# A change to a kernel

A Trainium2 kernel in Tile for eight cores. Each change is traced through the code before it is run; then its result is given, and at the end why.

## The inputs

From the reference program:

~~~python
D_MODEL = 1024
BATCH = 1
SEQ = 256
DEPTH = 2
HEAD_DIM = 64
NSA_HEADS = 8
NSA_KV_GROUPS = 2
NSA_CMP_BLOCK = 32
NSA_CMP_STRIDE = 16
NSA_CMP_HIDDEN = 128
NSA_SEL_BLOCK = 64
NSA_TOP_N = 16
NSA_WINDOW = 512
MOBA_HEADS = 8
MOBA_BLOCK = 256
MOBA_TOP_K = 3
GLA_HEADS = 4
GLA_DK = D_MODEL // (2 * GLA_HEADS)
GLA_DV = D_MODEL // GLA_HEADS
GLA_GATE_RANK = 16
GLA_TAU = 16.0
GLA_CHUNK = 64
Q_BLOCK = 32
LN_EPS = 1e-5
DEEPNORM_ALPHA = (2.0 * DEPTH) ** 0.25
DEEPNORM_BETA = (8.0 * DEPTH) ** -0.25
NEG = -1e30
FORCE_BONUS = 1e4
NSA_W = NSA_HEADS * HEAD_DIM
NSA_KV_W = NSA_KV_GROUPS * HEAD_DIM
MOBA_W = MOBA_HEADS * HEAD_DIM
MIX_W = NSA_W + MOBA_W
EVEN_SPLITS = (NSA_W, 6 * NSA_KV_W, 3 * NSA_HEADS, NSA_W, MOBA_W, MOBA_W, MOBA_W, MOBA_W)
EVEN_IN = sum(EVEN_SPLITS)
ODD_SPLITS = (GLA_HEADS * GLA_DK, GLA_HEADS * GLA_DK, GLA_HEADS * GLA_DV, GLA_GATE_RANK, GLA_HEADS * GLA_DV)
ODD_IN = sum(ODD_SPLITS)
kernel_name = "nsa_moba_gla_deepnorm_hybrid"
def setup_float32(seed: int = 0) -> dict:
    key = jax.random.key(0)
    ks = jax.random.split(key, 16)
    NE = (DEPTH + 1) // 2
    NO = DEPTH // 2
    f32 = jnp.float32
    def nrm(k, shape, scale):
        return jax.random.normal(k, shape, f32) * scale
    L, hd, HID = NSA_CMP_BLOCK, HEAD_DIM, NSA_CMP_HIDDEN
    return {
        "x": jax.random.normal(ks[0], (BATCH, SEQ, D_MODEL), f32),
        "ev_w_in": nrm(ks[1], (NE, D_MODEL, EVEN_IN), D_MODEL ** -0.5),
        "ev_cmp_pos": nrm(ks[2], (NE, 2, L, hd), 0.02),
        "ev_cmp_w1": nrm(ks[3], (NE, 2, L * hd, HID), (L * hd) ** -0.5),
        "ev_cmp_b1": nrm(ks[4], (NE, 2, HID), 0.01),
        "ev_cmp_w2": nrm(ks[5], (NE, 2, HID, hd), HID ** -0.5),
        "ev_w_out": nrm(ks[6], (NE, MIX_W, D_MODEL), DEEPNORM_BETA * MIX_W ** -0.5),
        "ev_ln_g": 1.0 + nrm(ks[7], (NE, D_MODEL), 0.01),
        "ev_ln_b": nrm(ks[8], (NE, D_MODEL), 0.01),
        "od_w_in": nrm(ks[9], (NO, D_MODEL, ODD_IN), D_MODEL ** -0.5),
        "od_gate_w2": nrm(ks[10], (NO, GLA_GATE_RANK, GLA_HEADS * GLA_DK), GLA_GATE_RANK ** -0.5),
        "od_gate_b": nrm(ks[11], (NO, GLA_HEADS * GLA_DK), 0.1),
        "od_gn_g": 1.0 + nrm(ks[12], (NO, GLA_HEADS * GLA_DV), 0.01),
        "od_w_out": nrm(ks[13], (NO, GLA_HEADS * GLA_DV, D_MODEL), DEEPNORM_BETA * (GLA_HEADS * GLA_DV) ** -0.5),
        "od_ln_g": 1.0 + nrm(ks[14], (NO, D_MODEL), 0.01),
        "od_ln_b": nrm(ks[15], (NO, D_MODEL), 0.01),
    }
def setup_float32(seed=0):
    import zlib
    import numpy as np
    out = dict(_drawn_inputs(seed))
    spreads = {}
    factors = {'ev_cmp_pos': 31.076,
     'ev_cmp_b1': 60.023,
     'ev_ln_g': 15.048,
     'ev_ln_b': 33.942,
     'od_gate_w2': 2.695,
     'od_gate_b': 6.244,
     'od_gn_g': 200.0,
     'od_ln_g': 189.898,
     'od_ln_b': 189.284}
    for name, (base, spread) in spreads.items():
        noise = np.random.default_rng([zlib.crc32(name.encode()), seed]).standard_normal(out[name].shape)
        drawn = base * np.exp(spread * noise) if base else spread * noise
        out[name] = __import__('jax').numpy.asarray(drawn.astype(out[name].dtype))
    for name, factor in factors.items():
        out[name] = (out[name] * factor).astype(out[name].dtype)
    return out
def setup_inputs():
    return {k: jnp.asarray(v).astype(jnp.bfloat16) for k, v in setup_float32(0).items()}
~~~

## The kernel

This version passes the check below.

~~~python
import numpy as np
import ml_dtypes
from concourse import mybir
import concourse.bass as bass
BF = mybir.dt.bfloat16
F32 = mybir.dt.float32
ACTF = mybir.ActivationFunctionType
ALU = mybir.AluOpType
AX = mybir.AxisListType
GROUPS = [list(range(8))]
ET = mybir.EngineType
ALPHA = float(4.0 ** 0.25)
AL_HI = float(ml_dtypes.bfloat16(ALPHA))
AL_LO = float(ml_dtypes.bfloat16(ALPHA - AL_HI))
EPS = 1e-5
NEG = -1e30
def input_shard_spec():
    return {}
def _consts():
    bf = ml_dtypes.bfloat16
    p = np.arange(128)
    ident = np.eye(128, dtype=np.float32)
    dm = np.zeros((128, 416), np.float32)
    q, k = p[:, None], p[None, :]
    dm[:, 128:256] = k - (q + 128)
    dm[:, 0:128] = dm[:, 256:384] = np.where(k <= q, k - q, NEG)
    cend = 16 * np.arange(15)[None, :] + 31
    for t in range(2):
        qq = q + 128 * t
        dm[:, 384 + 16 * t:384 + 16 * t + 15] = np.where(cend <= qq, cend - qq, NEG)
    slope = np.stack([ident * 2.0 ** -(c + 1) for c in range(8)])
    cval = np.zeros((128, 2, 15), np.float32)
    for t in range(2):
        cval[:, t] = (cend <= (q + 128 * t))
    s, t = p[:, None], p[None, :]
    T = np.zeros((128, 9, 128), np.float32)
    for li, m in enumerate((64, 32, 16, 8, 4, 2, 1)):
        b0 = (t // (2 * m)) * (2 * m)
        second = (t - b0) >= m
        T[:, li] = np.where(second, (s >= b0 + m) & (s <= t), (s >= t + 1) & (s <= b0 + m - 1))
    T[:, 7] = (s <= t)
    T[:, 8] = (s > t)
    m64 = np.zeros((128, 2, 128), np.float32)
    m64[:, 0] = (s < 64) & (t >= 64)
    m64[:, 1] = ((s // 64) == (t // 64)) & ((s % 64) < 32) & ((t % 64) >= 32)
    md = np.zeros((128, 6, 32), np.float32)
    jl, il = (p % 32)[:, None], np.arange(32)[None, :]
    for li, m in enumerate((16, 8, 4, 2, 1)):
        md[:, li] = ((jl // (2 * m)) == (il // (2 * m))) & ((jl % (2 * m)) < m) & ((il % (2 * m)) >= m)
    md[:, 5] = jl == il
    bmask = ((p // 32)[:, None, None] == np.arange(4)[None, :, None]) * np.ones((1, 1, 32))
    rowm = ((p[:, None] % 32) == (p[None, :] % 32)) / 1024.0
    cb = np.concatenate([ident, dm, cval.reshape(128, -1), np.zeros((128, 2)),
                         m64.reshape(128, -1), md.reshape(128, -1), bmask.reshape(128, -1)], axis=1).astype(bf)
    ct = T.reshape(128, -1).astype(bf)
    eflag = np.stack([np.full((128, 1), float(c % 2), np.float32) for c in range(8)])
    return cb, ct, slope.astype(bf), rowm.astype(np.float32), eflag
def kernel(tc, ins, outs):
    with tc.manual_schedule(engines={ET.PE, ET.Activation, ET.DVE, ET.SP}):
        _body(tc, ins, outs)
def _body(tc, ins, outs):
    nc = tc.nc
    V, S, P, G, SP = nc.vector, nc.scalar, nc.tensor, nc.gpsimd, nc.sync
    cb_np, ct_np, slope_np, rowm_np, eflag_np = _consts()
    cb_d = nc.inline_tensor(cb_np, name="c_cb")
    ct_d = nc.inline_tensor(ct_np, name="c_ct")
    sl_d = nc.inline_tensor(slope_np, name="c_sl")
    rowm_d = nc.inline_tensor(rowm_np, name="c_rowm")
    ef_d = nc.inline_tensor(eflag_np, name="c_ef")
    w0 = ins["ev_w_in"][0].rearrange("(k p) n -> p k n", p=128)
    w1i = ins["od_w_in"][0].rearrange("(k p) n -> p k n", p=128)
    with tc.sbuf_pool(name="sb", bufs=1) as sb, tc.psum_pool(name="ps", bufs=7) as ps, tc.psum_pool(name="psw", bufs=1) as psw:
        def bank(name, dt=F32, parts=128):
            return ps.tile([parts, 512 if dt == F32 else 1024], dt, name=name, tag="bank")
        def T(shape, dt, name):
            return sb.tile(shape, dt, name=name)
        wrm = T([128, 512], BF, "wrm")
        V.memset(wrm[:], 0.0)
        wbank = psw.tile([128, 512], F32, name="wbank")
        def warm(n):
            for _ in range(n):
                P.matmul(wbank[:], lhsT=wrm[:, 0:128], rhs=wrm[:], start=True, stop=True)
        NB = cb_np.shape[1]
        cb = T([128, NB], BF, "cb")
        xs = T([128, 2, 1024], BF, "xs")
        S.dma_start(out=cb[:, 0:128], in_=cb_d[:, 0:128])
        for t in range(2):
            S.dma_start(out=xs[:, t, :], in_=ins["x"][0, 128 * t:128 * t + 128, :])
        S.dma_start(out=cb[:, 128:576], in_=cb_d[:, 128:576])
        pid = SP.partition_id()
        grp = SP.snap(pid // 4)
        ckv = SP.snap((pid % 4) // 2)
        par = SP.snap(pid % 2)
        hd2 = SP.snap(pid // 2)
        S.preload_act_table_set("exp_and_others")
        pid_g = G.partition_id()
        pid_v = V.partition_id()
        par_v = V.snap(pid_v % 2)
        grp_v = V.snap(pid_v // 4)
        par_g = G.snap(pid_g % 2)
        ident = cb[:, 0:128]
        dmask = cb[:, 128:544]
        cval = cb[:, 544:574].rearrange("p (t n) -> p t n", t=2)
        m64 = cb[:, 576:832].rearrange("p (l i) -> p l i", l=2)
        md = cb[:, 832:1024].rearrange("p (l i) -> p l i", l=6)
        bmask = cb[:, 1024:1152].rearrange("p (b i) -> p b i", b=4)
        WA = T([128, 8, 128], BF, "WA")
        WB = T([128, 8, 128], BF, "WB")
        WC = T([128, 8, 128], BF, "WC")
        WV = T([128, 8, 192], BF, "WV")
        WZ = T([128, 8, 128], BF, "WZ")
        W3 = T([128, 8, 3], BF, "W3")
        slI = T([128, 128], BF, "slI")
        cw1 = T([64, 32, 64], BF, "cw1")
        cw2 = T([64, 64], BF, "cw2")
        cpos = T([32, 64], BF, "cpos")
        cb1 = T([64, 1], BF, "cb1")
        def ldw(dst, base, off):
            SP.dma_start(out=dst, in_=w0[:, :, bass.ds(base + off * 64, 64)])
        SP.dma_start(out=WC[:, :, 0:64], in_=w0[:, :, bass.ds(512 + ckv * 128 + grp * 64, 64)])
        ldw(WA[:, :, 0:64], 1816, pid)
        ldw(WA[:, :, 64:128], 0, pid)
        ldw(WB[:, :, 0:64], 2328, pid)
        ldw(WB[:, :, 64:128], 512 + 256, grp)
        SP.dma_start(out=slI[:], in_=sl_d[bass.ds(pid, 1), :, :].rearrange("o p f -> (o p) f"))
        SP.dma_start(out=cpos[:], in_=ins["ev_cmp_pos"][0, bass.ds(ckv, 1), :, :].rearrange("o l d -> (o l) d"))
        SP.dma_start(out=cw1[:], in_=ins["ev_cmp_w1"][0, bass.ds(ckv, 1), :, bass.ds(par * 64, 64)].rearrange("o (l d) h -> d (o l) h", d=64))
        SP.dma_start(out=W3[:], in_=w0[:, :, bass.ds(1280 + pid * 3, 3)])
        ldw(WC[:, :, 64:128], 512 + 512, grp)
        SP.dma_start(out=cb1[:], in_=ins["ev_cmp_b1"][0, bass.ds(ckv, 1), bass.ds(par * 64, 64)].rearrange("o h -> h o"))
        SP.dma_start(out=cw2[:], in_=ins["ev_cmp_w2"][0, bass.ds(ckv, 1), bass.ds(par * 64, 64), :].rearrange("o h d -> (o h) d"))
        ldw(WZ[:, :, 0:64], 1304, pid)
        ldw(WZ[:, :, 64:128], 3352, pid)
        ldw(WV[:, :, 0:64], 2840, pid)
        ldw(WV[:, :, 64:128], 512 + 384, grp)
        cr = T([128, 2, 128], BF, "cr")
        cmine = T([128, 16], BF, "cmine")
        G.memset(cmine[:], 0.0)
        onesr = T([1, 128], BF, "onesr")
        G.memset(onesr[:], 1.0)
        ones_v = T([128, 128], BF, "ones_v")
        G.memset(ones_v[:], 1.0 / 256.0)
        epst = T([128, 1], F32, "epst")
        G.memset(epst[:], EPS)
        for a, val in enumerate((AL_HI, AL_LO)):
            G.tensor_scalar(out=cr[:, a, :], in0=ident, scalar1=val, scalar2=None, op0=ALU.mult)
        wo0 = T([128, 8, 1024], BF, "wo0")
        wo1 = T([128, 8, 1024], BF, "wo1")
        rowm = T([128, 128], F32, "rowm")
        lg = T([128, 2, 2, 256], BF, "lg")
        Wg = T([128, 8, 16], BF, "Wg")
        gw2 = T([16, 128], BF, "gw2")
        gb = T([1, 128], BF, "gb")
        ct = T([128, 9, 128], BF, "ct")
        Wk = T([128, 8, 128], BF, "Wk")
        Wq = T([128, 8, 128], BF, "Wq")
        Wv = T([128, 8, 256], BF, "Wv")
        Wz = T([128, 8, 256], BF, "Wz")
        gnr = T([2, 128], BF, "gnr")
        efl = T([128, 1], F32, "efl")
        def ldlg(L, pre):
            for i, nm in enumerate(("_ln_g", "_ln_b")):
                src = ins[pre + nm][0:1, :].rearrange("o (c n) -> (o c) n", c=4)
                SP.dma_start(out=lg[:, L, i, :], in_=src.unsqueeze(1).to_broadcast([4, 32, 256]))
        def loads_v():
            ldw(WV[:, :, 128:192], 512 + 640, grp)
            SP.dma_start(out=rowm[:], in_=rowm_d[:, :])
            wo0v = ins["ev_w_out"][0].rearrange("(a r p) n -> a p r n", a=2, p=64)
            for q in range(4):
                for a in range(2):
                    SP.dma_start(out=wo0[64 * a:64 * a + 64, 2 * q:2 * q + 2, :], in_=wo0v[a][:, 2 * q:2 * q + 2, :])
            ldlg(0, "ev")
        def loads_2():
            SP.dma_start(out=Wg[:], in_=w1i[:, :, 2048:2064])
            SP.dma_start(out=gw2[:], in_=ins["od_gate_w2"][0, :, bass.ds(hd2 * 128, 128)])
            SP.dma_start(out=gb[:], in_=ins["od_gate_b"][0:1, bass.ds(hd2 * 128, 128)])
            SP.dma_start(out=ct[:], in_=ct_d[:, :].rearrange("p (l t) -> p l t", l=9))
            SP.dma_start(out=gnr[:], in_=ins["od_gn_g"][0:1, bass.ds(hd2 * 256, 256)].rearrange("o (v p) -> (o v) p", p=128))
            SP.dma_start(out=efl[:], in_=ef_d[bass.ds(pid, 1), :, :].rearrange("o p f -> (o p) f"))
            SP.dma_start(out=Wk[:], in_=w1i[:, :, bass.ds(512 + hd2 * 128, 128)])
            SP.dma_start(out=Wq[:], in_=w1i[:, :, bass.ds(hd2 * 128, 128)])
        def loads_3():
            SP.dma_start(out=Wv[:], in_=w1i[:, :, bass.ds(1024 + hd2 * 256, 256)])
            SP.dma_start(out=cb[:, 576:NB], in_=cb_d[:, 576:NB])
            SP.dma_start(out=Wz[:], in_=w1i[:, :, bass.ds(2064 + hd2 * 256, 256)])
            wo1v = ins["od_w_out"][0].rearrange("(k p) n -> p k n", p=128)
            for q in range(4):
                SP.dma_start(out=wo1[:, 2 * q:2 * q + 2, :], in_=wo1v[:, 2 * q:2 * q + 2, :])
            ldlg(1, "od")
        def rsqrt(out, var, tmp, scale=1.0):
            S.activation(out=tmp, in_=var, func=ACTF.Ln, bias=epst[:], scale=scale)
            return S.activation(out=out, in_=tmp, func=ACTF.Exp, scale=-0.5)
        xT = T([128, 8, 256], BF, "xT")
        warm(7)
        for t in range(2):
            for k0_, k1_ in ((0, 5), (5, 8)):
                xp = bank(f"xp{t}{k0_}", BF)
                for k in range(k0_, k1_):
                    P.transpose(xp[:, 128 * (k - k0_):128 * (k - k0_) + 128], xs[:, t, 128 * k:128 * k + 128], ident)
                cp = V.tensor_copy if k0_ == 0 else S.copy
                cp(out=xT[:, k0_:k1_, 128 * t:128 * t + 128], in_=xp[:, 0:128 * (k1_ - k0_)].rearrange("p (k n) -> p k n", n=128))
        xo = T([128, 8, 2, 16], BF, "xo")
        G.tensor_copy(out=xo[:], in_=xT[:].rearrange("p k (e s f) -> p k e s f", e=2, s=8)[:, :, :, bass.ds(pid_g, 1), :].rearrange("p k e s f -> p k e (s f)"))
        KW = T([128, 256], BF, "KW")
        QA = T([128, 256], BF, "QA")
        KA = T([128, 256], BF, "KA")
        CB = T([64, 32, 16], BF, "CB")
        def projT(W, name, lo, hi):
            pt = bank(name)
            for k in range(8):
                P.matmul(pt[lo:hi, 0:256], lhsT=W[:, k, lo:hi], rhs=xT[:, k, :], start=(k == 0), stop=(k == 7))
            return pt
        def qk_bias(br):
            s = bank(f"s{br}")
            P.matmul(s[:, 0:384], lhsT=slI[:], rhs=dmask[:, 0:384], start=True, stop=False)
            return s
        def qk_mm(s, q, kT, r0):
            P.matmul(s[:, 0:128], lhsT=q[r0:r0 + 64, 0:128], rhs=kT[r0:r0 + 64, 0:128], start=False, stop=False)
            P.matmul(s[:, 128:384], lhsT=q[r0:r0 + 64, 128:256], rhs=kT[r0:r0 + 64, :], start=False, stop=True)
        def rowmax(br, s):
            nm = T([128, 2], F32, f"nm{br}")
            V.tensor_reduce(out=nm[:, 0:1], in_=s[:, 0:128], axis=AX.X, op=ALU.max, negate=True)
            V.tensor_reduce(out=nm[:, 1:2], in_=s[:, 128:384], axis=AX.X, op=ALU.max, negate=True)
            return nm
        def exps(br, s, nm):
            pr = T([128, 3, 128], BF, f"pr{br}")
            sm = T([128, 2], F32, f"sm{br}")
            S.activation(out=pr[:, 0, :], in_=s[:, 0:128], func=ACTF.Exp, bias=nm[:, 0:1], accum_out=sm[:, 0:1])
            S.activation(out=pr[:, 1:3, :].rearrange("p a b -> p (a b)"), in_=s[:, 128:384], func=ACTF.Exp, bias=nm[:, 1:2], accum_out=sm[:, 1:2])
            return pr, sm
        def probs(br, s):
            return exps(br, s, rowmax(br, s))
        def scale_p(br, pr, sm, gate):
            rc = T([128, 2], F32, f"rc{br}")
            V.reciprocal(out=rc[:], in_=sm[:])
            for t, sl in ((0, slice(0, 1)), (1, slice(1, 3))):
                V.tensor_scalar(out=pr[:, sl, :], in0=pr[:, sl, :], scalar1=rc[:, t:t + 1], scalar2=gate(t), op0=ALU.mult, op1=ALU.mult)
        def flip(br, pr):
            tp = bank(f"tp{br}", BF)
            for b in range(3):
                P.transpose(tp[:, 128 * b:128 * b + 128], pr[:, b, :], ident)
            return tp
        def flipped(br, tp, copy):
            pT = T([128, 3, 128], BF, f"pT{br}")
            copy(out=pT[:].rearrange("p a b -> p (a b)"), in_=tp[:, 0:384])
            return pT
        pc = projT(WC, "pc", 0, 64)
        cin = pc[0:64, 0:256]
        cwin = bass.AP(tensor=cin.tensor, offset=cin.offset, ap=[list(cin.ap[0]), [1, 32], [16, 15]])
        V.tensor_copy(out=CB[:, :, 0:15], in_=cwin)
        pA = projT(WA, "pA", 0, 128)
        V.tensor_scalar(out=QA[:], in0=pA[:, 0:256], scalar1=0.125, scalar2=None, op0=ALU.mult)
        warm(1)
        s_m = qk_bias("m")
        s_s = qk_bias("s")
        pB = projT(WB, "pB", 0, 128)
        pp = bank("pp", BF)
        P.transpose(pp[0:64, 0:32], cpos[:], ident[0:32, 0:32])
        S.copy(out=KA[:], in_=pB[:, 0:256])
        V.tensor_copy(out=CB[:, :, 15:16], in_=pp[0:64, 0:32].rearrange("p (l o) -> p l o", o=1))
        warm(1)
        qk_mm(s_m, QA, KA, 0)
        qk_mm(s_s, QA, KA, 64)
        hp = bank("hp")
        for l in range(32):
            P.matmul(hp[0:64, 0:16], lhsT=cw1[:, l, :], rhs=CB[:, l, :], start=(l == 0), stop=(l == 31))
        prm, smm = probs("m", s_m)
        nms = rowmax("s", s_s)
        hb = T([64, 2], F32, "hb")
        V.tensor_tensor(out=hb[:, 0:1], in0=hp[0:64, 15:16], in1=cb1[:], op=ALU.add)
        V.tensor_scalar(out=hb[:, 1:2], in0=hb[:, 0:1], scalar1=0.5, scalar2=None, op0=ALU.mult)
        he = T([64, 15], F32, "he")
        S.activation(out=he[:], in_=hp[0:64, 0:15], func=ACTF.Tanh, bias=hb[:, 1:2], scale=0.5)
        ht = T([64, 15], F32, "ht")
        V.tensor_scalar(out=ht[:], in0=hp[0:64, 0:15], scalar1=hb[:, 0:1], scalar2=0.5, op0=ALU.add, op1=ALU.mult)
        V.memset(WV[0:1, 0, 128:129], 0.0)
        loads_v()
        g3 = bank("g3")
        g3v = g3[:, 0:6].rearrange("p (t n) -> p t n", t=2)
        for t in range(2):
            for k in range(8):
                P.matmul(g3v[:, t, :], lhsT=xT[:, k, 128 * t:128 * t + 128], rhs=W3[:, k, :], start=(k == 0), stop=(k == 7))
        pw = projT(WC, "pw", 64, 128)
        gq = T([128, 2, 3], F32, "gq")
        S.activation(out=gq[:], in_=g3v, func=ACTF.Tanh, scale=0.5)
        prs, sms = exps("s", s_s, nms)
        hh = T([64, 15], BF, "hh")
        V.scalar_tensor_tensor(out=hh[:], in0=he[:], scalar=1.0, in1=ht[:], op0=ALU.add, op1=ALU.mult)
        s_w = qk_bias("w")
        kp = bank("kp")
        P.matmul(kp[64:128, 0:15], lhsT=cw2[:], rhs=hh[:], start=True, stop=True)
        scale_p("m", prm, smm, lambda t: 0.5)
        V.tensor_copy(out=cmine[64:128, 0:15], in_=kp[64:128, 0:15])
        call = T([128, 8, 16], BF, "call")
        with tc.collective(replica_groups=GROUPS, shared_outs=[call[:]], sems=1) as cc:
            (recv,) = cc.sems
            inc = cc.remote_dma_broadcast_einops(call[:], cmine[:], remote_sem=recv, repeat="R p f -> S p R f")
            cc.wait_inc(recv, inc, acquire=[call[:]])
        V.tensor_copy(out=KW[64:128, :], in_=pw[64:128, 0:256])
        V.tensor_scalar(out=gq[:], in0=gq[:], scalar1=1.0, scalar2=0.25, op0=ALU.add, op1=ALU.mult)
        cvg = T([128, 2, 15], F32, "cvg")
        for t in range(2):
            G.tensor_scalar(out=cvg[:, t, :], in0=cval[:, t, :], scalar1=gq[:, t, 0:1], scalar2=None, op0=ALU.mult)
        tpm = flip("m", prm)
        pTm = flipped("m", tpm, S.copy)
        qk_mm(s_w, QA, KW, 64)
        scale_p("s", prs, sms, lambda t: gq[:, t, 1:2])
        zt = projT(WZ, "zt", 0, 128)
        tps = flip("s", prs)
        pTs = flipped("s", tps, S.copy)
        nmw = rowmax("w", s_w)
        prw, smw = exps("w", s_w, nmw)
        th = T([128, 256], F32, "th")
        S.activation(out=th[:], in_=zt[:, 0:256], func=ACTF.Tanh, scale=0.5)
        kcv = T([128, 4, 16], BF, "kcv")
        V.tensor_copy(out=kcv[64:128, :, :], in_=call[64:128, bass.ds(grp_v * 4, 4), :])
        VT = T([128, 2, 192], BF, "VT")
        ob = bank("ob")
        def vproj(b):
            pv = bank(f"pv{b}")
            pvv = pv[:, 0:128].rearrange("p (t n) -> p t n", t=2)
            for t in range(2):
                for k in range(8):
                    P.matmul(pvv[:, t, :], lhsT=xT[:, k, 128 * t:128 * t + 128], rhs=WV[:, k, 64 * b:64 * b + 64], start=(k == 0), stop=(k == 7))
            S.copy(out=VT[:, :, 64 * b:64 * b + 64], in_=pvv)
        def pv_mm(b, pT, o, first, last):
            P.matmul(o[:, 0:256], lhsT=VT[:, 0, 64 * b:64 * b + 64], rhs=pT[:, 0:2, :].rearrange("p a b -> p (a b)"), start=first, stop=False)
            P.matmul(o[:, 128:256], lhsT=VT[:, 1, 64 * b:64 * b + 64], rhs=pT[:, 2, :], start=False, stop=last)
        vproj(0)
        vproj(1)
        cs = bank("cs")
        csv = cs[:, 0:32].rearrange("p (t n) -> p t n", t=2)
        for t in range(2):
            P.matmul(csv[:, t, 0:15], lhsT=slI[:], rhs=dmask[:, 384 + 16 * t:384 + 16 * t + 15], start=True, stop=False)
            for u in range(2):
                P.matmul(csv[:, t, 0:15], lhsT=QA[64:128, 128 * t:128 * t + 128], rhs=kcv[64:128, u, 0:15], start=False, stop=(u == 1))
        vcp = bank("vcp")
        for u in range(2):
            P.matmul(vcp[0:15, 0:64], lhsT=kcv[64:128, 2 + u, 0:15], rhs=ident[64:128, 64:128], start=(u == 0), stop=(u == 1))
        pv_mm(0, pTm, ob[64:128], True, True)
        pv_mm(1, pTs, ob[0:64], True, False)
        nmc = T([128, 2], F32, "nmc")
        V.tensor_reduce(out=nmc[:], in_=csv[:, :, 0:15], axis=AX.X, op=ALU.max, negate=True)
        prc = T([128, 2, 15], BF, "prc")
        smc = T([128, 2], F32, "smc")
        for t in range(2):
            S.activation(out=prc[:, t, :], in_=csv[:, t, 0:15], func=ACTF.Exp, bias=nmc[:, t:t + 1], accum_out=smc[:, t:t + 1])
        scale_p("w", prw, smw, lambda t: gq[:, t, 2:3])
        tpw = flip("w", prw)
        vc = T([15, 64], BF, "vc")
        S.copy(out=vc[:], in_=vcp[0:15, 0:64])
        vproj(2)
        S.preload_act_table_set("natural_log_exp_and_others")
        rcc = T([128, 2], F32, "rcc")
        V.reciprocal(out=rcc[:], in_=smc[:])
        for t in range(2):
            V.scalar_tensor_tensor(out=prc[:, t, :], in0=prc[:, t, :], scalar=rcc[:, t:t + 1], in1=cvg[:, t, :], op0=ALU.mult, op1=ALU.mult)
        pTw = flipped("w", tpw, V.tensor_copy)
        pct = bank("pct", BF)
        for t in range(2):
            P.transpose(pct[0:15, 128 * t:128 * t + 128], prc[:, t, :], ident)
        pcT = T([15, 256], BF, "pcT")
        V.tensor_copy(out=pcT[:], in_=pct[0:15, 0:256])
        zs = T([128, 256], F32, "zs")
        V.scalar_tensor_tensor(out=zs[:], in0=th[:], scalar=1.0, in1=zt[:, 0:256], op0=ALU.add, op1=ALU.mult)
        pv_mm(2, pTw, ob[0:64], False, False)
        P.matmul(ob[0:64, 0:256], lhsT=vc[:], rhs=pcT[:], start=False, stop=True)
        ogT = T([128, 256], BF, "ogT")
        V.tensor_tensor(out=ogT[:], in0=ob[:, 0:256], in1=zs[:], op=ALU.mult)
        V.memset(Wg[0:1, 0, 0:1], 0.0)
        loads_2()
        oR = T([128, 8, 2, 16], BF, "oR")
        with tc.collective(replica_groups=GROUPS, shared_outs=[oR[:]], sems=1) as cc:
            (recv,) = cc.sems
            inc = cc.remote_dma_broadcast_einops(oR[:], ogT[:].rearrange("p (e g) -> p e g", e=2), remote_sem=recv, rearrange="R p e (S f) -> S p R e f")
            cc.wait_inc(recv, inc, acquire=[oR[:]])
        def residual(y, lhs):
            for a in range(2):
                for hb2 in range(2):
                    for cg in range(4):
                        P.matmul(y[hb2][32 * cg:32 * cg + 32, 0:128], lhsT=lhs(2 * cg + hb2), rhs=cr[:, a, :], start=(a == 0), stop=False, tile_position=(0, 32 * cg))
        def out_proj(y, lhs, wo, gap):
            for kt in range(8):
                if gap and kt % 2 == 0:
                    warm(gap)
                for hb2 in range(2):
                    for cg in range(4):
                        P.matmul(y[hb2][32 * cg:32 * cg + 32, 0:128], lhsT=lhs(kt), rhs=wo[:, kt, 256 * cg + 128 * hb2:256 * cg + 128 * hb2 + 128], start=False, stop=(kt == 7), tile_position=(0, 32 * cg))
        def layer_norm(y, L, out, fill):
            st = T([128, 4], F32, f"st{L}")
            junk = T([128, 2, 128], BF, f"junk{L}")
            V.tensor_reduce(out=st[:, 0:1], in_=y[0][:, 0:128], axis=AX.X, op=ALU.add)
            S.activation(out=junk[:, 1, :], in_=y[1][:, 0:128], func=ACTF.Square, accum_out=st[:, 3:4])
            V.tensor_reduce(out=st[:, 2:3], in_=y[1][:, 0:128], axis=AX.X, op=ALU.add)
            S.activation(out=junk[:, 0, :], in_=y[0][:, 0:128], func=ACTF.Square, accum_out=st[:, 1:2])
            fs = bank(f"fs{L}")
            P.matmul(fs[:, 0:2], lhsT=rowm[:], rhs=st[:, 0:2], start=True, stop=False)
            P.matmul(fs[:, 0:2], lhsT=rowm[:], rhs=st[:, 2:4], start=False, stop=True)
            if fill:
                fill()
            ms = T([128, 4], F32, f"ms{L}")
            V.tensor_copy(out=ms[:, 0:2], in_=fs[:, 0:2])
            V.scalar_tensor_tensor(out=ms[:, 2:3], in0=ms[:, 0:1], scalar=ms[:, 0:1], in1=ms[:, 1:2], op0=ALU.mult, op1=ALU.subtract)
            rsqrt(ms[:, 3:4], ms[:, 2:3], ms[:, 2:3], scale=-1.0)
            fo = [bank(f"fo{L}{h}") for h in range(2)]
            for h in range(2):
                V.scalar_tensor_tensor(out=fo[h][:, 0:128], in0=y[h][:, 0:128], scalar=ms[:, 0:1], in1=lg[:, L, 0, 128 * h:128 * h + 128], op0=ALU.subtract, op1=ALU.mult)
            for h in range(2):
                V.scalar_tensor_tensor(out=out[:, 128 * h:128 * h + 128], in0=fo[h][:, 0:128], scalar=ms[:, 3:4], in1=lg[:, L, 1, 128 * h:128 * h + 128], op0=ALU.mult, op1=ALU.add)
        y0 = [bank("y0a"), bank("y0b")]
        residual(y0, lambda kt: xo[:, kt, :, :].rearrange("p e f -> p (e f)"))
        warm(4)
        out_proj(y0, lambda kt: oR[:, kt, :, :].rearrange("p e f -> p (e f)"), wo0, 0)
        warm(2)
        xr = T([128, 256], BF, "xr")
        wgp = bank("wgp", BF)
        gnp = bank("gnp", BF)
        def fill():
            for k in range(8):
                P.transpose(wgp[0:16, 128 * k:128 * k + 128], Wg[:, k, :], ident)
            P.transpose(gnp[:, 0:2], gnr[:], ident[0:2, 0:2])
            warm(1)
        layer_norm(y0, 0, xr[:], fill)
        x1m = T([128, 2, 4, 32], BF, "x1m")
        WgT = T([16, 1024], BF, "WgT")
        S.copy(out=WgT[:], in_=wgp[0:16, :])
        for hb2 in range(2):
            xtp = bank(f"xtp{hb2}", BF)
            P.transpose(xtp[:, 0:128], xr[:, 128 * hb2:128 * hb2 + 128], ident)
            V.tensor_copy(out=x1m[:, hb2, :, :].rearrange("p c r -> p (c r)"), in_=xtp[:, 0:128])
        V.memset(Wv[0:1, 0, 0:1], 0.0)
        loads_3()
        x1 = [T([128, 8, 8, 16], BF, f"x1_{h}") for h in range(2)]
        with tc.collective(replica_groups=GROUPS, shared_outs=[x1[0][:], x1[1][:]], sems=2) as cc:
            incs = []
            for h in range(2):
                incs.append(cc.remote_dma_broadcast_einops(x1[h][:], x1m[:, h, :, :].rearrange("p c (e f) -> p (c e) f", e=2), remote_sem=cc.sems[h], repeat="R p k f -> S p k R f"))
            for h in range(2):
                cc.wait_inc(cc.sems[h], incs[h], acquire=[x1[h][:]])
        gn = T([128, 2], F32, "gn")
        V.tensor_copy(out=gn[:], in_=gnp[:, 0:2])
        We = T([128, 8, 128], BF, "We")
        for hf in range(2):
            wep = bank(f"wep{hf}")
            for k in range(4):
                P.matmul(wep[:, 128 * k:128 * k + 128], lhsT=WgT[:, 128 * (4 * hf + k):128 * (4 * hf + k) + 128], rhs=gw2[:], start=True, stop=True)
            if hf == 0:
                S.copy(out=We[:, 0:4, :].rearrange("p a b -> p (a b)"), in_=wep[:])
            else:
                V.tensor_copy(out=We[:, 4:8, :].rearrange("p a b -> p (a b)"), in_=wep[:])
        warm(5)
        x1o = T([128, 2, 4, 128], BF, "x1o")
        for h in range(2):
            V.tensor_copy(out=x1o[:, h], in_=x1[h][:].rearrange("p (c e) s f -> p c e (s f)", e=2)[:, :, bass.ds(par_v, 1), :].rearrange("p c e n -> p c (e n)"))
        KT = [(h, c) for h in range(2) for c in range(4)]
        def t0(h, c):
            return x1[h][:, 2 * c, :, :].rearrange("p s f -> p (s f)")
        def to(h, c):
            return x1o[:, h, c, :]
        la = T([128, 2, 128], BF, "la")
        def gate_mm(t, tok):
            up = bank(f"up{t}")
            P.matmul(up[:, 0:128], lhsT=onesr[:], rhs=gb[:], start=True, stop=False)
            for i, (h, c) in enumerate(KT):
                P.matmul(up[:, 0:128], lhsT=tok(h, c), rhs=We[:, 2 * c + h, :], start=False, stop=(i == 7))
            return up
        def gate_act(t, up):
            ua = T([128, 128], F32, f"ua{t}")
            S.activation(out=ua[:], in_=up[:, 0:128], func=ACTF.Abs)
            S.activation(out=ua[:], in_=ua[:], func=ACTF.Exp, scale=-1.0)
            S.activation(out=ua[:], in_=ua[:], func=ACTF.Ln, bias=1.0)
            V.scalar_tensor_tensor(out=la[:, t, :], in0=up[:, 0:128], scalar=0.0, in1=ua[:], op0=ALU.min, op1=ALU.subtract)
        QK = T([128, 2, 128], BF, "QK")
        k0 = T([128, 128], BF, "k0")
        def dproj(W, tok, name):
            pt = bank(name)
            for i, (h, c) in enumerate(KT):
                P.matmul(pt[:, 0:128], lhsT=W[:, 2 * c + h, :], rhs=tok(h, c), start=(i == 0), stop=(i == 7))
            return pt
        up1 = gate_mm(1, to)
        ko = dproj(Wk, to, "ko")
        V.tensor_copy(out=QK[:, 0, :], in_=ko[:, 0:128])
        gate_act(1, up1)
        qo = dproj(Wq, to, "qo")
        V.tensor_scalar(out=QK[:, 1, :], in0=qo[:, 0:128], scalar1=float(128.0 ** -0.5), scalar2=None, op0=ALU.mult)
        E = T([128, 9, 128], BF, "E")
        X = T([128, 7, 128], BF, "X")
        Ef = E[:].rearrange("p l t -> p (l t)")
        ctf = ct[:].rearrange("p l t -> p (l t)")
        def decay(c0, c1, t):
            dp = bank(f"dp{c0}")
            P.matmul(dp[:, 0:c1 - c0], lhsT=la[:, t, :], rhs=ctf[:, c0:c1], start=True, stop=True)
            S.activation(out=Ef[:, c0:c1], in_=dp[:, 0:c1 - c0], func=ACTF.Exp, scale=1.0 / 16.0)
        def xmul(li, m):
            qk0 = QK[:]
            comp = bass.AP(tensor=qk0.tensor, offset=qk0.offset, ap=[list(qk0.ap[0]), [2 * m, 64 // m], [128 + m, 2], [1, m]])
            V.tensor_tensor(out=X[:, li, :].rearrange("p (b h j) -> p b h j", h=2, j=m), in0=E[:, li, :].rearrange("p (b h j) -> p b h j", h=2, j=m), in1=comp, op=ALU.mult)
        kt0 = dproj(Wk, t0, "kt0")
        V.tensor_scalar(out=k0[:], in0=kt0[:, 0:128], scalar1=efl[:], scalar2=None, op0=ALU.mult)
        decay(512, 1024, 1)
        decay(0, 512, 1)
        up0 = gate_mm(0, t0)
        Xq = T([128, 128], BF, "Xq")
        Xk = T([128, 128], BF, "Xk")
        vv = T([128, 2, 256], BF, "vv")
        def vproj1(t, tok):
            vp1 = bank(f"vp1{t}")
            for i, (h, c) in enumerate(KT):
                P.matmul(vp1[:, 0:256], lhsT=tok(h, c), rhs=Wv[:, 2 * c + h, :], start=(i == 0), stop=(i == 7))
            S.copy(out=vv[:, t, :], in_=vp1[:, 0:256])
        for li, m in ((4, 4), (5, 2), (6, 1), (3, 8), (2, 16), (1, 32), (0, 64)):
            xmul(li, m)
        gate_act(0, up0)
        vproj1(1, to)
        gp = bank("gp")
        gpv = gp[:, 0:192].rearrange("p (l i) -> p l i", l=6)
        for li in (5, 2, 3, 4, 1, 0):
            for b in range(4):
                sl = slice(32 * b, 32 * b + 32)
                if li < 5:
                    P.matmul(gpv[sl, li, :], lhsT=X[:, 2 + li, sl], rhs=X[:, 2 + li, sl], start=True, stop=True, tile_position=(0, 32 * b))
                else:
                    P.matmul(gpv[sl, li, :], lhsT=QK[:, 0, sl], rhs=QK[:, 1, sl], start=True, stop=True, tile_position=(0, 32 * b))
        ap64 = bank("ap64")
        for li in range(2):
            P.matmul(ap64[:, 128 * li:128 * li + 128], lhsT=X[:, li, :], rhs=X[:, li, :], start=True, stop=True)
        AT = T([128, 4, 128], BF, "AT")
        gm = T([128, 6, 32], F32, "gm")
        V.tensor_tensor(out=gm[:], in0=gpv, in1=md, op=ALU.mult)
        gr = T([128, 32], BF, "gr")
        with nc.allow_low_precision(reason="attention weights rounded to bf16 for the value matmul"):
            V.tensor_reduce(out=gr[:], in_=gm[:].rearrange("p l i -> p i l"), axis=AX.X, op=ALU.add)
        V.tensor_tensor(out=AT[:, 2, :].rearrange("p (b i) -> p b i", b=4), in0=gr[:].unsqueeze(1).to_broadcast([128, 4, 32]), in1=bmask, op=ALU.mult)
        V.tensor_tensor(out=AT[:, 0:2, :], in0=ap64[:, 0:256].rearrange("p (l i) -> p l i", l=2), in1=m64, op=ALU.mult)
        decay(1024, 1152, 0)
        zp1 = bank("zp1")
        zv = zp1[:, 0:256].rearrange("p (v n) -> p v n", v=2)
        for v in range(2):
            for i, (h, c) in enumerate(KT):
                P.matmul(zv[:, v, :], lhsT=Wz[:, 2 * c + h, 128 * v:128 * v + 128], rhs=to(h, c), start=(i == 0), stop=(i == 7))
        ze = T([128, 2, 128], F32, "ze")
        S.activation(out=ze[:], in_=zv, func=ACTF.Abs)
        S.activation(out=ze[:], in_=ze[:], func=ACTF.Exp, scale=-1.0)
        S.activation(out=ze[:], in_=ze[:], func=ACTF.Ln, bias=1.0)
        V.tensor_tensor(out=Xq[:], in0=E[:, 7, :], in1=QK[:, 1, :], op=ALU.mult)
        V.tensor_tensor(out=Xk[:], in0=E[:, 8, :], in1=k0[:], op=ALU.mult)
        vproj1(0, t0)
        xp1 = bank("xp1")
        P.matmul(xp1[:, 0:128], lhsT=Xk[:], rhs=Xq[:], start=True, stop=True)
        V.tensor_copy(out=AT[:, 3, :], in_=xp1[:, 0:128])
        V.scalar_tensor_tensor(out=ze[:], in0=zv, scalar=0.0, in1=ze[:], op0=ALU.min, op1=ALU.subtract)
        S.activation(out=ze[:], in_=ze[:], func=ACTF.Exp)
        zg = T([128, 2, 128], F32, "zg")
        opn = bank("opn")
        ov = opn[:, 0:256].rearrange("p (v n) -> p v n", v=2)
        for v in range(2):
            for i, l in enumerate((0, 1, 2, 3)):
                P.matmul(ov[:, v, :], lhsT=vv[:, 0 if l == 3 else 1, 128 * v:128 * v + 128], rhs=AT[:, l, :], start=(i == 0), stop=(i == 3))
        sq = T([128, 2, 128], BF, "sq")
        S.activation(out=sq[:], in_=ov, func=ACTF.Square)
        for v in range(2):
            V.scalar_tensor_tensor(out=zg[:, v, :], in0=zv[:, v, :], scalar=gn[:, v:v + 1], in1=ze[:, v, :], op0=ALU.mult, op1=ALU.mult)
        ow = T([128, 2, 128], F32, "ow")
        V.tensor_tensor(out=ow[:], in0=ov, in1=zg[:], op=ALU.mult)
        msp = bank("msp")
        for v in range(2):
            P.matmul(msp[:, 0:128], lhsT=ones_v[:], rhs=sq[:, v, :], start=(v == 0), stop=(v == 1))
        rsp = bank("rsp")
        rsl = T([128, 128], F32, "rsl")
        rsqrt(rsp[:, 0:128], msp[:, 0:128], rsl[:])
        of = T([128, 2, 128], BF, "of")
        V.tensor_tensor(out=of[:], in0=ow[:], in1=rsp[:, 0:128].unsqueeze(1).to_broadcast([128, 2, 128]), op=ALU.mult)
        oR1 = T([128, 2, 8, 16], BF, "oR1")
        with tc.collective(replica_groups=GROUPS, shared_outs=[oR1[:]], sems=1) as cc:
            (recv,) = cc.sems
            inc = cc.remote_dma_broadcast_einops(oR1[:], of[:], remote_sem=recv, rearrange="R p v (S f) -> S p v R f")
            cc.wait_inc(recv, inc, acquire=[oR1[:]])
        yf = [bank("yfa"), bank("yfb")]
        residual(yf, lambda kt: x1m[:, kt % 2, kt // 2, :])
        warm(5)
        out_proj(yf, lambda kt: oR1[:, kt % 2, 2 * (kt // 2):2 * (kt // 2) + 2, :].rearrange("p a f -> p (a f)"), wo1, 0)
        fin = T([128, 256], BF, "fin")
        layer_norm(yf, 1, fin[:], None)
        full = T([128, 8, 256], BF, "full")
        with tc.collective(replica_groups=GROUPS, shared_outs=[full[:]], sems=1) as cc:
            (recv,) = cc.sems
            inc = cc.remote_dma_broadcast_einops(full[:], fin[:], remote_sem=recv, repeat="R (g f) c -> S (R f) g c", sizes={"f": 16})
            cc.wait_inc(recv, inc, acquire=[full[:]])
        for e in range(2):
            eng = SP if e == 0 else S
            eng.dma_start(out=outs[0][0, 128 * e:128 * e + 128, :].rearrange("p (g c) -> p g c", g=4), in_=full[:].rearrange("p (g e) c -> p g e c", e=2)[:, :, e, :])
~~~

## The check

Each version is built for the chip and then run in the instruction-level simulator with its race detector on. The run must end, and the outputs must be finite and agree with the reference within bounds. A version can fail by a data race, a semaphore race, a deadlock, NaN or inf, wrong values, a read of memory that it has not written, or a refusal by the build. The simulator fills memory that was never written with NaN and refuses most reads of bytes that still belong to an earlier tile. Tile gives a tile its slot at its first write; tiles of one tag take their slots in the order in which the code first writes them, while other ready work may be reordered; a deadlock over slots is found when the kernel is built.

## Change 1, to the kernel above

~~~diff
--- before.py
+++ after.py
@@ -2,6 +2,7 @@
 import ml_dtypes
 from concourse import mybir
 import concourse.bass as bass
+from concourse.libnrt import CoreAddress, get_dma_mask_from_physical, logical_to_physical_core_id
 BF = mybir.dt.bfloat16
 F32 = mybir.dt.float32
 ACTF = mybir.ActivationFunctionType
@@ -144,6 +145,8 @@
         G.memset(epst[:], EPS)
         for a, val in enumerate((AL_HI, AL_LO)):
             G.tensor_scalar(out=cr[:, a, :], in0=ident, scalar1=val, scalar2=None, op0=ALU.mult)
+        full = T([128, 8, 256], BF, "full")
+        G.memset(full[:], 0.0)
         wo0 = T([128, 8, 1024], BF, "wo0")
         wo1 = T([128, 8, 1024], BF, "wo1")
         rowm = T([128, 128], F32, "rowm")
@@ -581,11 +584,31 @@
         out_proj(yf, lambda kt: oR1[:, kt % 2, 2 * (kt // 2):2 * (kt // 2) + 2, :].rearrange("p a f -> p (a f)"), wo1, 0)
         fin = T([128, 256], BF, "fin")
         layer_norm(yf, 1, fin[:], None)
-        full = T([128, 8, 256], BF, "full")
         with tc.collective(replica_groups=GROUPS, shared_outs=[full[:]], sems=1) as cc:
             (recv,) = cc.sems
-            inc = cc.remote_dma_broadcast_einops(full[:], fin[:], remote_sem=recv, repeat="R (g f) c -> S (R f) g c", sizes={"f": 16})
-            cc.wait_inc(recv, inc, acquire=[full[:]])
+            for arm in tc.SwitchCoreId([ET.Pool], n=128):
+                base = arm.logical - arm.logical % 8
+                r = arm.logical % 8
+                dst = logical_to_physical_core_id(base, arm.node_id_4)
+                to = CoreAddress.from_physical(dst)
+                mask = get_dma_mask_from_physical(arm.pa.phys, dst)
+                lanes = [b for b in range(16) if mask >> b & 1]
+                each = len(lanes) // 8
+                cc.remote_dma_fused([
+                    bass.RemoteDMATransfer(
+                        dma_engine_mask=sum(1 << b for b in lanes[each * g:each * g + each]),
+                        srcs=[fin[16 * g:16 * g + 16, :]],
+                        dsts=[bass.Dst(full[16 * r:16 * r + 16, g, :], rid=to.rid, pnc=to.pnc, write_sem=recv.sem)],
+                        alu_op=bass.HOSTGEN_ALU_COPY,
+                    )
+                    for g in range(8)
+                ])
+                if r == 0:
+                    total = 0
+                    for q in range(8):
+                        src = logical_to_physical_core_id(base + q, arm.node_id_4)
+                        total += bin(get_dma_mask_from_physical(src, dst)).count("1")
+                    cc.wait_inc(recv, total, acquire=[full[:]])
         for e in range(2):
             eng = SP if e == 0 else S
             eng.dma_start(out=outs[0][0, 128 * e:128 * e + 128, :].rearrange("p (g c) -> p g c", g=4), in_=full[:].rearrange("p (g e) c -> p g e c", e=2)[:, :, e, :])
~~~

### Trace

1. The diff, hunk by hunk.
 - Import hunk: three names, `CoreAddress`, `get_dma_mask_from_physical` and `logical_to_physical_core_id`.
 - Hunk at `epst`: `full` [128, 8, 256] bf16 is created early and Pool runs `G.memset(full[:], 0.0)`.
 - Last hunk: the later creation of `full` goes. The broadcast becomes a switch over core ids on Pool, with eight fused transfers per core, 16 partitions of `fin` each, into `full[16 * r:16 * r + 16, g, :]`. The `wait_inc` now stands under `if r == 0`. The output DMAs are unchanged.

2. Space and slot of `full`. It takes 8·256·2 = 4096 bytes per partition. `sb` has `bufs=1` and the default tag is the variable or given name, so `full` has its own slot before and after the change. Nothing else in `sb` is named `full`. The total is unchanged, and only the first write moves.

3. Legality of the memset. Pool writes SBUF, which it may do, and the bf16 operand starts on its element size. `manual_schedule` lists PE, Activation, DVE and SP, so Pool stays with the scheduler. Its Pool neighbours are the `cr` multiplications before and `xo` after. Neither touches `full`, so no cross-core stale read on the Q7 cores can arise here.

4. Does the memset race with remote writes into `full`? The collective still names `shared_outs=[full[:]]`, so the memset is an earlier local access of a declared output. A collective has ready signals for which its peers wait. Core 0's memset precedes its own ready signal by the dependency on `full`. The data sent is `fin`, which depends on four earlier exchanges among the same cores. With the ready signal standing between the memset and the peers' writes, this closes.

5. Index map. The old pattern `R (g f) c -> S (R f) g c` with f = 16 gives full[16R + f, g, c] = fin_R[16g + f, c].
 - Rank 0, g = 0: source rows 0 to 15 go to `full[0:16, 0, :]`.
 - Rank 3, g = 4: source rows 64 to 79 go to `full[48:64, 4, :]`.
 - Rank 7, g = 7: source rows 112 to 127 go to `full[112:128, 7, :]`.
 Each transfer is [16, 256] on both sides. The 64 rectangles are disjoint and fill all of core 0's `full`. The layout on the destination core is right.

6. Semaphore count. If a mask has 16 bits, `each` = 16 // 8 = 2, and the slices lanes[0:2], lanes[2:4], up to lanes[14:16] use every lane once. Eight transfers on two engines give 16 increments per source, if each engine adds one. The receiver's `total` counts the bits of the same masks, 8·16 = 128. With an 8-bit mask, `each` = 1 and the sum is 64 on both sides. A mask whose count is not a multiple of 8 would leave lanes unused and the wait too high. The mask function's body is not printed, so no fault can be rested on that. The Trainium skill's DMA page says of a DMA that only the full 16 means that all data has landed, and `total` is the full count here.

7. Does a missing wait leave an unsatisfied or stray semaphore? On ranks 1 to 7 no transfer names that rank as destination, so `recv` there gets no increment and no wait is needed. On rank 0 the wait covers all eight sources, its own included. A wait for 128 against 128 increments ends. No cycle appears: senders need only `fin` and the ready signals.

8. Is `fin` overwritten while a sender is still reading? No instruction after `layer_norm(yf, 1, fin[:], None)` writes `fin`, and its tag has one tile. This closes without any wait.

9. Who reads `full` on rank 0? Two output DMAs, on SP and Activation, read [:, :, e, :] through the rearrangement `p (g e) c`. They follow the `acquire=[full[:]]` in the arm for r == 0. Tracing sees that access, so the DMAs wait for the switch. Data has then landed.

10. Who writes `full` on rank 1 to 7? The destination in every arm is `dst = logical_to_physical_core_id(base, arm.node_id_4)` with `base = arm.logical - arm.logical % 8`. For logical 0 base is 0; for logical 3 it is 0; for logical 7 it is 0. So `to` names one core for all eight arms, and `dsts` holds a single `bass.Dst`. Before, `S` ran over all eight receivers. On rank 5 the only writer of `full` is therefore the memset.

11. What do ranks 1 to 7 put out? The two `eng.dma_start` lines stand outside the switch and run on every core. On rank 5 they copy 128·2048 zeros into `outs[0][0, 0:128]` and `outs[0][0, 128:256]`. The memory was written, so neither NaN nor a read of unwritten bytes follows. The zeros are finite, and with `od_ln_g` and `od_ln_b` scaled by about 189 the reference is far from zero. No later line exchanges data, so those seven outputs stay zero.

12. Is each core's output compared? The check says the outputs must agree with the reference. `input_shard_spec` returns nothing, and the passing code gave every core the complete result. No printed line restricts the comparison to rank 0. The memset hints that the other outputs are meant to be ignored, but that is a hint and not a line of the check.

13. Weighing. Index map, counts, slot and ordering close on the printed lines. The one finding certain on every schedule is the zero output on seven of eight cores. If only rank 0 is compared, the version would pass, with the split of lanes by `len(lanes) // 8` as the riskiest access, closed by the matching popcount. On the printed lines the forecast is finite but wrong values, with considerable doubt over which core is read.

Verdict before the run: it gives wrong values (chance of passing: 45 in 100).

### Result

The version passed the check.

## Why change 1 passed

A near version read memory that it had not written, or went out of bounds:

~~~text
concourse.bass_interp.WorkerFailure: Worker process crashed during simulation: 4 (exit code 1), 5 (exit code 1), 7 (exit code 1)
Worker 4 raised RuntimeError: Attempt to read data for sbuf tensor full_1004 (id: 114) accessed memory that's uninitialized
(The other workers' errors are in this exception's `raised`, and on stderr.)
~~~

From that version to this one:

~~~diff
--- before.py
+++ after.py
@@ -146,4 +146,6 @@
         for a, val in enumerate((AL_HI, AL_LO)):
             G.tensor_scalar(out=cr[:, a, :], in0=ident, scalar1=val, scalar2=None, op0=ALU.mult)
+        full = T([128, 8, 256], BF, "full")
+        G.memset(full[:], 0.0)
         wo0 = T([128, 8, 1024], BF, "wo0")
         wo1 = T([128, 8, 1024], BF, "wo1")
@@ -583,5 +585,4 @@
         fin = T([128, 256], BF, "fin")
         layer_norm(yf, 1, fin[:], None)
-        full = T([128, 8, 256], BF, "full")
         with tc.collective(replica_groups=GROUPS, shared_outs=[full[:]], sems=1) as cc:
             (recv,) = cc.sems
~~~

The easiest place to break was ranks 1 to 7. Every arm computes `dst` from `base`, so only rank 0 receives pushes, while both `eng.dma_start` lines read `full` on every core. On the other seven ranks `G.memset(full[:], 0.0)` is the only write to those bytes.

The near version lacked that line. Worker 4 stopped with "Attempt to read data for sbuf tensor full_1004" on uninitialized memory, and workers 5 and 7 are listed as crashed too. The message names no instruction; the reader is likely one of the two output DMAs. The deciding rule comes from the message and the check: most reads of never-written bytes are refused, as this read of `full` was.

On rank 0 the 64 rectangles fill `full`, and `total` sums the popcounts of the masks that the senders split. `wait_inc` executes nothing by itself. The output DMAs stand after the join, so they wait for the largest count over the arms, and the join pads the arms that announce none, those with `r` from 1 to 7.

Seven ranks then write zeros and the version still passed, so the comparison cannot have demanded the full result from each of them. That is inferred from the pass; the comparison code is not printed.

In the original kernel the broadcast with `S` on the destination side wrote `full` on every core.

On a chip. No chip run of this version is shown, and a pass in the simulator leaves that open.

The trace in hindsight. Step 12 went wrong. It took "No printed line restricts the comparison to rank 0" as support for a comparison on every core, although no printed line showed that either. The printed code did point the other way: a gather aimed only at `base`, a wait only under `if r == 0`, and a memset whose one effect is to make the other ranks' reads defined. Steps 10 and 11 traced the zeros correctly, and step 13 called the finding certain while its effect on the verdict was not.

Step 7 is also loose. It says that ranks 1 to 7 need no wait, but the join pads them up to the largest total, and a read of `full` after it waits for that. Step 9 places the order in the arm's `acquire`; `wait_inc` holds no engine, and it is the dependent DMA after the join that waits.

In step 6 the figure 128 assumes 16 bits per mask, which is not printed. The agreement of senders and receiver rests on using the same masks, provided each count divides by 8.

To carry over. When an all-core broadcast becomes a gather to one core, check that whatever the other cores still read has been written there, and hold a verdict of wrong values on those cores open unless the code shows that their outputs are compared.
